# A change to a kernel

A Trainium2 kernel in raw Bass. Each change is traced through the code before it is run; then its result is given, and at the end why.

## The inputs

From the reference program:

~~~python
D_MODEL = 1024
BATCH = 1
SEQ = 1024
DEPTH = 1
PLE_DIM = 256
EXPAND = 2
D_MIX = EXPAND * D_MODEL
D_HGRN = D_MIX // 2
D_FOX = D_MIX - D_HGRN
HGRN_HEAD_DIM = 128
HGRN_HEADS = D_HGRN // HGRN_HEAD_DIM
FOX_HEAD_DIM = 64
FOX_HEADS = D_FOX // FOX_HEAD_DIM
HGRN_CHUNK = 32
FOX_BLOCK = 128
NORM_EPS = 1e-6
D_IN = 4 * D_HGRN + 4 * D_FOX + FOX_HEADS
SPLIT_POINTS = tuple(D_HGRN * j for j in range(1, 5)) + tuple(4 * D_HGRN + D_FOX * j for j in range(1, 5))
DEPTH_2 = 2
GRID_W = 64
CTX_LEN = 256
N_MIXERS = 2
HEAD_DIM = 64
N_HEADS = D_MODEL // HEAD_DIM
A_KV_HEADS = 4
A_GROUPS = N_HEADS // A_KV_HEADS
A_WINDOW = 128
A_BLOCK = 128
A_INNER = N_HEADS * HEAD_DIM
A_KV_DIM = A_KV_HEADS * HEAD_DIM
A_IN_DIM = 2 * A_INNER + 2 * A_KV_DIM
B_KH_MAX = 8
B_KW = 16
B_QW = 16
B_REG_W = 2 * B_KW
B_INNER = N_HEADS * HEAD_DIM
B_IN_DIM = 4 * B_INNER
ROPE_BASE = 10000.0
LN_EPS = 1e-5
NEG_INF = -1e30
DEEPNORM_ALPHA = (2.0 * DEPTH_2) ** 0.25
N_LAYERS_B = DEPTH_2 // 2
def setup_inputs(seed=0):
    out = dict(first_inputs(seed))
    for name, value in second_inputs(seed + 1).items():
        if name != "x":
            out[name + "_2"] = value
    return out
def setup_inputs(seed=0):
    import zlib
    import numpy as np
    out = dict(_drawn_inputs(seed))
    spreads = {}
    factors = {'b_ada_2': 8.0, 'a_sink_2': 45.56, 'b_rel_bias_2': 4.457, 'ctx_2': 2.828}
    for name, (base, spread) in spreads.items():
        noise = np.random.default_rng([zlib.crc32(name.encode()), seed]).standard_normal(out[name].shape)
        drawn = base * np.exp(spread * noise) if base else spread * noise
        out[name] = __import__('jax').numpy.asarray(drawn.astype(out[name].dtype))
    for name, factor in factors.items():
        out[name] = (out[name] * factor).astype(out[name].dtype)
    return out
~~~

## The kernel

This version passes the check below. Parts that the changes do not touch are left out, as marked.

~~~python
from contextlib import ExitStack
import numpy as np
import concourse.bass as bass
from concourse import mybir
F32 = mybir.dt.float32
F32R = mybir.dt.float32r
ALU = mybir.AluOpType
ACT = mybir.ActivationFunctionType
AX = mybir.AxisListType.X
ds = bass.ds
P = 128
T = 1024
D = 1024
C = 256
TC = T + C
KT = D // P
CH = 512
PLE = 256
HG = 8
PAIRS = 8
HD = 64
HGRN_CHUNK = 32
LEVELS = 7
GRID_W = 64
BIG = -1e30
EPS = 1e-6
LN_EPS = 1e-5
ALPHA = (2.0 * 2) ** 0.25
ADA_UNITS = 48
V_NORM, V_GN, V_FINAL, V_LNG, V_LNB, V_BADA, V_LB, V_END = 0, 8, 16, 24, 40, 56, 104, 112
K_ID, K_TRI, K_WIN, K_COL, K_ROW, K_END = 0, 128, 256, 256 + 640, 256 + 640 + 64, 256 + 640 + 64 + 9
U_HGRN = 0
U_FZ = U_HGRN + 4 * HG
U_FOX = U_FZ + 2
U_OUT = U_FOX + 4 * PAIRS
U_PLE = U_OUT + 2 * KT
U_GATE = U_PLE + 2
U_A = U_GATE + KT
U_A_OUT = U_A + 20
U_B = U_A_OUT + KT
U_B_OUT = U_B + 4 * PAIRS
UNITS = U_B_OUT + KT
assert UNITS % 2 == 0
def build_program(nc, a):
    ctx = ExitStack()
    def sb(name, shape, dt=F32, at=None):
        return (at or ctx).enter_context(nc.sbuf_tensor(name, shape, dt))
    def sem(name):
        return ctx.enter_context(nc.semaphore(name))
    with ctx:
        ps = ctx.enter_context(nc.psum_tensor("ps", [P, 8 * CH], F32))
        def bank(b, n=1):
            return ps[:, b * CH:(b + n) * CH]
        h_dram = nc.dram_tensor("residual", [KT, P, TC], F32).ap()
        y_dram = nc.dram_tensor("y_parts", [2, 17, P, TC], F32).ap()
        consts = sb("consts", [P, K_END])
        vecs = sb("vecs", [P, V_END])
        ident = consts[:, K_ID:K_ID + P]
# ... lines 59 to 68 left out
        def whi(slot, k):
            return w_hi[:, slot, k * P:(k + 1) * P]
        def wlo(slot, k):
            return w_lo[:, slot, k * P:(k + 1) * P]
# ... lines 73 to 76 left out
        w_used = sem("w_used")
# ... lines 78 to 86 left out
        def token_means(pe, src, cols, b, k, n=KT):
            for j in range(cols // P):
                mm = pe.matmul(ps[:, b * CH + j:b * CH + j + 1], src[:, j * P:(j + 1) * P], ones_mean[:, 0:1],
                               start=k == 0 and j == 0, stop=k == n - 1 and (j + 1) * P == cols)
            return mm
        def standard_deviations(act, cols, b, eps):
            n = cols // P
            nc.scalar.activation(std[:, 0:n], ps[:, b * CH:b * CH + n], ACT.Sqrt, bias=eps).then_inc(stat_sd, 1)
        def inverse_diagonals(dve, cols, diag, norm):
            n = cols // P
            dve.wait_ge(stat_sd, norm)
            dve.reciprocal(std[:, 0:n], std[:, 0:n])
            dve.drain()
            dve.scalar_tensor_tensor(diag[:, 0:cols].rearrange("p (j t) -> p j t", t=P),
                                     ident.unsqueeze(1).broadcast_to([P, n, P]), float(D),
                                     std[:, 0:n].unsqueeze(2).broadcast_to([P, n, P]), ALU.mult, ALU.mult
                                     ).then_inc(stat_diag, 1)
        def spread_rows(pe, cols, diag, b, norm):
            pe.wait_ge(stat_diag, norm)
            for c in range(0, cols, CH):
                w = min(CH, cols - c)
                mm = pe.matmul(ps[:, b * CH + c:b * CH + c + w], ones_mean[:], diag[:, c:c + w], start=True, stop=True)
            mm.then_inc(stat_row, 1)
# ... lines 110 to 128 left out
        def stream_loads(sp):
            for s in range(2):
                sp.dma_start(raw[:, s, :], a["w_stream"][s]).then_inc(raw_loaded[s], 16)
        def stream_loads_to(sp, n0, n1):
            with sp.Fori(n0 // 2, n1 // 2) as i:
                for s in range(2):
                    sp.wait_ge(w_ready, i * 2 + (s - 1))
                    sp.dma_start(raw[:, s, :], a["w_stream"][ds(i * 2 + s, 1)].rearrange("a p n -> (a p) n")
                                 ).then_inc(raw_loaded[s], 16)
        def split_unit(pool, s):
            zero = small[:, 0:1].broadcast_to([P, KT * P])
            pool.tensor_tensor(w_hi[:, s, :], raw[:, s, :], zero, ALU.add)
            pool.drain()
            pool.tensor_tensor(w_lo[:, s, :], raw[:, s, :], w_hi[:, s, :].bitcast(F32),
                               ALU.subtract).then_inc(w_ready, 1)
        def stream_splits(pool):
            pool.wait_ge(consts_set, 1)
            for s in range(2):
                pool.wait_ge(raw_loaded[s], 16)
                split_unit(pool, s)
            with pool.Fori(1, UNITS // 2) as i:
                for s in range(2):
                    pool.wait_ge(raw_loaded[s], i * 16 + 16)
                    pool.wait_ge(w_used, i * 2 + (s - 1))
                    split_unit(pool, s)
# ... lines 154 to 162 left out
        def norm1_act(act):
            for k in range(KT):
                act.wait_ge(x_loaded[k // 2], 16)
                if k >= 2:
                    act.wait_ge(n1_sum, k - 1)
                nc.scalar.activation(sq1[:, k % 2, :], x_sb[:, k, :], ACT.Square).then_inc(n1_sq, 1)
            act.wait_ge(consts_set, 1)
            act.wait_ge(n1_sum, KT)
            standard_deviations(act, T, 2, small[:, 1:2])
            for k in range(KT):
                act.wait_ge(n1_scaled, k + 1)
                nc.scalar.copy(u_hi[:, k, :], x_sb[:, k, :]).then_inc(n1_hi, 1)
        def norm1_pe(pe):
            pe.wait_ge(consts_set, 1)
            for k in range(KT):
                pe.wait_ge(n1_sq, k + 1)
                token_means(pe, sq1[:, k % 2, :], T, 2, k).then_inc(n1_sum, 1)
            spread_rows(pe, T, diag1, 6, 1)
# ... lines 181 to 189 left out
            def low(k):
                dve.wait_ge(n1_hi, k + 1)
                dve.tensor_tensor(u_lo[:, k, :], x_sb[:, k, :], u_hi[:, k, :].bitcast(F32),
                                  ALU.subtract).then_inc(u_ready, 1)
# ... lines 194 to 257 left out
        def hgrn_pe(pe):
            def turn_outputs(h):
                pe.wait_ge(h_start, 1)
                pe.wait_ge(h_on, h)
                for j in range(8):
                    mm = pe.transpose(ps[:, 6 * CH + j * P:6 * CH + (j + 1) * P], o_n[:, j * P:(j + 1) * P], ident)
                mm.then_inc(h_y, 1)
            with pe.Fori(0, HG) as h:
                n = h * 4 + U_HGRN
                def unit(j, b, waits):
                    project(pe, n + j, j % 2, u_hi, u_lo,
                            [(slice(c * CH, c * CH + CH), bank(b + c), waits if c == 0 else []) for c in range(2)],
                            h_chunk, ready=(lambda k: (u_ready, k + 1)) if j == 0 else None)
# ... lines 271 to 292 left out
                for lv in range(LEVELS):
                    pe.wait_ge(h_sc, h * 8 + max(lv - 2, 0 if lv < 2 else 1))
                    H = 1 << lv
# ... lines 296 to 315 left out
        def hgrn_act(act):
# ... lines 317 to 319 left out
            act.wait_ge(lb_set, 2)
            nc.scalar.activation(lnom[:], lnom[:], ACT.Ln, bias=1.0, scale=-1.0).then_inc(lb_exp, 1)
            def high_part(h):
                act.wait_ge(h_yt, h + 1)
                act.wait_ge(h_spill, h * 32)
                nc.scalar.copy(yh_hi[:], o_n[:]).then_inc(h_hi, 1)
            def spill(h):
                act.wait_ge(h_lo, h + 1)
                for part, src in ((0, yh_hi), (1, yh_lo)):
                    row = y_dram[part, h, :, 0:T] if isinstance(h, int) else (
                        y_dram[part, ds(h, 1), :, 0:T].rearrange("a p t -> (a p) t"))
                    act.dma_start(row, src[:].bitcast(F32)).then_inc(h_spill, 16)
            with act.Fori(0, HG) as h:
# ... lines 333 to 352 left out
                act.wait_ge(w_used, h * 4 + 2)
                nc.scalar.activation(q_t[:], bank(2, 2), ACT.Copy, scale=float(P) ** -0.5).then_inc(h_q, 1)
                spill(h)
                act.wait_ge(h_chunk, h * 4 + 3)
                act.wait_ge(w_used, h * 4 + 3)
                nc.scalar.copy(i_t[:], bank(4, 2)).then_inc(h_it, 1)
                act.wait_ge(h_chunk, h * 4 + 4)
                act.wait_ge(w_used, h * 4 + 4)
                nc.scalar.activation(silu_h[:], bank(0, 2), ACT.Silu).then_inc(h_sg, 1)
                act.wait_ge(h_tr, h * 2 + 1)
                nc.scalar.copy(i_tok[:].rearrange("p j t -> p (j t)"), bank(6, 2)).then_inc(h_tok, 1)
                act.wait_ge(h_tr, h * 2 + 2)
                nc.scalar.copy(k_tok[:].rearrange("p j t -> p (j t)"), bank(6, 2)).then_inc(h_tok, 1)
                for j in range(8):
                    if j % 4 == 0:
# ... lines 368 to 370 left out
                act.drain()
                nc.scalar.activation(ssq[:], ssq[:], ACT.Sqrt, bias=small[:, 1:2], scale=1.0 / P).then_inc(h_sd, 1)
            high_part(HG)
            spill(HG)
        def hgrn_dve(dve):
# ... lines 376 to 390 left out
            def gate_outputs(h):
                dve.wait_ge(h_y, h + 1)
                dve.scalar_tensor_tensor(o_n[:], bank(6, 2), head_vec[:, 0:1], silu_h[:],
                                         ALU.mult, ALU.mult).then_inc(h_yt, 1)
            def low_part(h):
                dve.wait_ge(h_hi, h + 1)
                dve.tensor_tensor(yh_lo[:], o_n[:], yh_hi[:].bitcast(F32), ALU.subtract).then_inc(h_lo, 1)
            with dve.Fori(0, HG) as h:
# ... lines 399 to 423 left out
                for lv in range(LEVELS):
                    H = 1 << lv
# ... lines 426 to 435 left out
                for lv in range(LEVELS):
                    H = 1 << lv
# ... lines 438 to 445 left out
                for lv in range(LEVELS):
                    H = 1 << lv
# ... lines 448 to 455 left out
                def mask_level(lv):
                    dve.wait_ge(h_lv, h * 8 + (lv + 2))
                    dve.tensor_tensor(pairs[:, lv % 2, :].rearrange("p (j t) -> p j t", t=HD),
                                      bank((lv + 2) % 4).rearrange("p (j t) -> p j t", t=HD),
                                      hgrn_masks[:, 0, lv * HD:(lv + 1) * HD].unsqueeze(1).broadcast_to([P, 8, HD]),
                                      ALU.mult).then_inc(h_sc, 1)
                mask_level(0)
                for lv in range(LEVELS):
# ... lines 464 to 466 left out
                    H = 1 << lv
# ... lines 468 to 486 left out
        class Attention:
# ... lines 488 to 518 left out
                def add(group, eng, cost):
                    load[eng] += cost
                    self.place.append(self.copier.count(eng))
                    self.v_place.append(sum(g[0] == "P" for g in self.groups))
                    self.groups.append(group)
                    self.copier.append(eng)
                    self.steps.append(("T", len(self.groups) - 1))
                def value():
                    g = waiting.pop(0)
                    self.steps.append(("V", g))
                    _, u, _, c1 = self.groups[g]
                    if u % 2 and c1 == len(self.blocks[u // 2]["chunks"]):
                        self.steps.append(("O", u // 2))
                        for hf, bs in enumerate(self.halves):
                            if u // 2 == bs[-1]:
                                late.append(hf)
# ... lines 535 to 561 left out
            def first_block(self, bs):
                return min(self.blocks[b]["b"] for b in bs)
            def last_group(self, u):
                return max(g for g, x in enumerate(self.groups) if x[0] == "P" and x[1] == u)
            def all_copied(self, it):
                return [(self.copied[e], it * self.copies[e]) for e in ("act", "dve")]
            def group_copied(self, it, g):
                e = self.copier[g]
                return self.copied[e], it * self.copies[e] + (self.place[g] + 1)
            def pe(self, pe, it, k2a, k2b, v, before):
                for step in self.steps:
# ... lines 573 to 584 left out
                    elif step[0] == "T":
# ... lines 586 to 589 left out
                        if self.groups[g][0] == "P":
# ... lines 591 to 594 left out
                            for c in range(c0, c1):
                                pc, n, _ = self.blocks[u // 2]["chunks"][c]
                                mm = pe.transpose(out[0:n, (c - c0) * P:(c - c0 + 1) * P],
                                                  self.l[:, u % 3, pc:pc + n], ident)
                        else:
                            bs = self.halves[self.groups[g][1]]
                            pe.wait_ge(self.left, it * self.NB + (bs[-1] + 1))
                            for b in bs:
                                i = self.blocks[b]["b"] - self.first_block(bs)
                                mm = pe.transpose(out[:, i * P:(i + 1) * P], self.o_tok[:, b, :], ident)
                        mm.then_inc(self.turned, 1)
                    elif step[0] == "V":
# ... lines 607 to 623 left out
            def act(self, act, it):
                for step in self.steps:
                    if step[0] == "S":
                        u = step[1]
                        w = self.blocks[u // 2]["width"]
                        act.wait_ge(self.shifted, it * self.NA + (u + 1))
                        nc.scalar.activation(self.l[:, u % 3, 0:w], self.l[:, u % 3, 0:w], ACT.Exp, scale=-1.0,
                                             bias=self.nm[:, u, 1:2], accum_out=self.rs[:, u:u + 1]
                                             ).then_inc(self.exped, 1)
                    elif step[0] == "T" and self.copier[step[1]] == "act":
                        self.copy_group(act, it, step[1], nc.scalar.copy)
            def copy_group(self, eng, it, g, copy):
                _, u, c0, c1 = self.groups[g]
                eng.wait_ge(self.turned, it * self.NG + (g + 1))
# ... lines 638 to 642 left out
                if n < P:
                    ins = copy(self.pt[0:n, i % 3, full:full + P], src[0:n, full:full + P])
                if full:
                    ins = copy(self.pt[:, i % 3, 0:full], src[:, 0:full])
                ins.then_inc(self.copied[self.copier[g]], 1)
            def dve(self, dve, it, start, masks):
                start(self.nm[:, :, 0].rearrange("p (b h) -> p b h", h=2))
                dve.drain()
                for step in self.steps:
# ... lines 652 to 667 left out
                    elif step[0] == "T" and self.copier[step[1]] == "dve":
# ... lines 669 to 675 left out
                        dve.tensor_tensor(self.y[:, t0:t0 + n], ps[:, (4 + g % 2) * CH:(4 + g % 2) * CH + n],
                                          self.silu[:, t0:t0 + n], ALU.mult).then_inc(self.copied["dve"], 1)
                    elif step[0] == "O":
                        b = step[1]
# ... lines 680 to 686 left out
            def finish_act(self, act, it, y_index, cols):
                act.wait_ge(self.copied["dve"], (it + 1) * self.copies["dve"])
                act.wait_ge(self.spilled, it * 32)
                nc.scalar.copy(self.y_hi[:], self.y[:]).then_inc(self.hi_done, 1)
                act.wait_ge(self.lo_done, it + 1)
                for part, src in ((0, self.y_hi), (1, self.y_lo)):
                    act.dma_start(y_dram[part, ds(y_index, 1), :, 0:cols].rearrange("a p t -> (a p) t"),
                                  src[:].bitcast(F32)).then_inc(self.spilled, 16)
            def finish_dve(self, dve, it):
                dve.wait_ge(self.hi_done, it + 1)
                dve.tensor_tensor(self.y_lo[:], self.y[:], self.y_hi[:].bitcast(F32),
                                  ALU.subtract).then_inc(self.lo_done, 1)
        def rows_of(hd):
            return slice(hd * HD, hd * HD + HD)
        ph3 = ctx.enter_context(ExitStack())
        def fox_block(b):
            w = (b + 1) * P
            first = max(min(w, CH) if w <= CH else w // 2 // P * P, 2 * P)
            runs = [(CH - first, 0, first)]
            if w > first:
                runs.append((CH, first, w - first))
            return {"b": b, "width": w, "first": CH - first, "runs": runs,
                    "chunks": [(c * P, P, c) for c in range(b + 1)]}
        FOX_ORDER = [4, 7, 5, 6, 3, 0, 2, 1]
# ... lines 711 to 740 left out
        nf_dram = nc.dram_tensor("nf_rows", [16, T], F32).ap()
        def fz_pe(pe):
            pe.wait_ge(h_sc, 8 * HG)
            project(pe, U_FZ, 0, u_hi, u_lo, [(slice(c * CH, c * CH + CH), bank(2 + c), []) for c in range(2)], h_chunk)
            pe.wait_ge(w_ready, U_FZ + 2)
            pe.drain().then_inc(w_used, 1)
        def fz_act_part(act):
# ... lines 748 to 757 left out
            act.drain()
            nc.scalar.activation(nf[r], nf[r], ACT.Exp, scale=-1.0)
            act.drain()
            nc.scalar.activation(nf[r], nf[r], ACT.Ln, bias=1.0).then_inc(fz_act, 1)
# ... lines 762 to 766 left out
        def fz_dve(dve):
            dve.wait_ge(h_spill, 32 * (HG + 1))
            dve.memset(nf_b[0:16, 0, :], 1.0)
            dve.drain().then_inc(area3, 1)
            dve.wait_ge(fz_act, 1)
            r = slice(0, 16)
            dve.scalar_tensor_tensor(nf_t[r], nf_t[r], 0.0, nf[r], ALU.min, ALU.subtract)
            dve.drain()
            dve.tensor_tensor_scan(nf[r], nf_b[r, 0, :], nf_t[r], 0.0, ALU.mult, ALU.subtract)
            dve.drain().then_inc(fz_done, 1)
        def fox_pe(pe):
            with pe.Fori(0, PAIRS) as it:
                n = it * 4 + U_FOX
                def unit(j, b, waits):
                    project(pe, n + j, j % 2, u_hi, u_lo,
                            [(slice(c * CH, c * CH + CH), bank(b + c), waits if c == 0 else []) for c in range(2)],
                            fox.chunk)
# ... lines 784 to 788 left out
                for j in range(8):
                    mm = pe.transpose(ps[:, 4 * CH + j * P:4 * CH + (j + 1) * P], fx_vt[:, j * P:(j + 1) * P], ident)
                mm.then_inc(f_vt, 1)
                fox.pe(pe, it, fx_k2a, fx_k2b, [(fx_v, rows_of(hd)) for hd in range(2)],
# ... lines 793 to 795 left out
        def fox_act(act):
            act.wait_ge(area3, 1)
            with act.Fori(0, PAIRS) as it:
# ... lines 799 to 802 left out
                def load_ada(half):
                    act.wait_ge(ada_done, it * 2 + half)
                    for j in range(3):
                        act.dma_start(ada_w[:, j, :], a["w_ada"][ds(it * 6 + (3 * half + j), 1)
                                                                 ].rearrange("a p n -> (a p) n")
                                      ).then_inc(ada_loaded, 16)
# ... lines 809 to 811 left out
                for hd in range(2):
                    ins = nc.scalar.activation(fox.q2[hd][0:HD, :], bank(0, 2)[rows_of(hd)], ACT.Copy, scale=HD ** -0.5)
                ins.then_inc(f_hi, 1)
                act.wait_ge(fox.chunk, it * 4 + 2)
                act.wait_ge(w_used, it * 4 + (U_FOX + 2))
                for hd in range(2):
                    for half in range(2):
                        ins = nc.scalar.copy(fx_k2a[hd][rows_of(half), :], bank(2, 2)[rows_of(hd)])
                ins.then_inc(f_hi, 1)
                load_ada(1)
                act.wait_ge(fox.chunk, it * 4 + 3)
                act.wait_ge(w_used, it * 4 + (U_FOX + 3))
                nc.scalar.copy(fx_vt[:], bank(4, 2)).then_inc(f_v, 1)
                act.wait_ge(fox.chunk, it * 4 + 4)
                act.wait_ge(w_used, it * 4 + (U_FOX + 4))
                nc.scalar.activation(fox.silu[:], bank(6, 2), ACT.Silu).then_inc(f_g, 1)
                act.wait_ge(f_vt, it + 1)
                nc.scalar.copy(fx_v[:].rearrange("p j t -> p (j t)"), bank(4, 2)).then_inc(f_vc, 1)
                fox.act(act, it)
                fox.finish_act(act, it, it + (1 + HG), T)
# ... lines 832 to 835 left out
                def dot_ada(half):
                    for j in range(3):
                        for i in range(2):
                            k = 6 * half + 2 * j + i
                            dve.wait_ge(ada_loaded, it * 96 + 48 * (half + 1))
                            dve.memset(ada_acc[:, k:k + 1], 0.0)
                            dve.drain()
                            ins = dve.tensor_tensor_reduce(fox.l[:, i, :], ada_w[:, j, :], cond[:, i, :], 1.0,
                                                           ada_acc[:, k:k + 1], ALU.mult, ALU.add,
                                                           ada_acc[:, k:k + 1])
                    ins.then_inc(ada_done, 1)
# ... lines 847 to 867 left out
                def masks(u):
                    b, hd = FOX_ORDER[u // 2], u % 2
                    dve.memset(fox.mark[:, u:u + 1], 0.0)
                    return (([(0, b * P, nf_b[:, hd, 0:b * P])] if b else [])
                            + [(b * P, P, nf_tri[:, hd, b * P:(b + 1) * P])])
# ... lines 873 to 875 left out
        ph4 = ctx.enter_context(ExitStack())
        y_parts = [(sb(f"y_hi{i}", [P, KT, T], F32R, ph4), sb(f"y_lo{i}", [P, KT, T], F32R, ph4)) for i in range(2)]
        h_area = ctx.enter_context(ExitStack())
        h_sb = sb("h_sb", [P, KT, T], at=h_area)
# ... lines 880 to 909 left out
        def two_chunks(b, waits):
            return [(slice(c * CH, c * CH + CH), bank(b + c), waits if c == 0 else []) for c in range(2)]
        def load_hgrn_parts(sp):
            sp.wait_ge(w_used, U_OUT)
            sp.wait_ge(h_spill, 32 * (HG + 1))
            for k in range(KT):
                for part in range(2):
                    sp.dma_start(y_parts[0][part][:, k, :].bitcast(F32), y_dram[part, 1 + k, :, 0:T]
                                 ).then_inc(y4_loaded[0], 16)
        def out1_pe(pe):
            with pe.Fori(0, 2) as i:
                for r in range(2):
                    pe.wait_ge(y4_loaded[r], 16 * 16)
                    for m in range(4):
                        free = [(o_added, i * (m + 1)), (fox.left, PAIRS * fox.NB)] + fox.all_copied(PAIRS)
                        project(pe, i * 8 + (U_OUT + 4 * r + m), m % 2, *y_parts[r],
                                two_chunks(2 * m, [] if r else free), o_chunk, start=r == 0, stop=r == 1)
        def out1_act(act):
            act.wait_ge(fox.spilled, 32 * PAIRS)
            act.wait_ge(fox.valued, PAIRS * fox.NV)
            for k in range(KT):
# ... lines 931 to 939 left out
        def out1_dve(dve):
            with dve.Fori(0, 2) as i:
                for m in range(4):
                    dve.wait_ge(x4_loaded, i * 64 + (32 * (m // 2) + 32))
                    dve.wait_ge(o_chunk, i * 8 + (4 + m + 1))
                    dve.wait_ge(w_used, i * 8 + (U_OUT + 4 + m + 1))
                    dve.tensor_tensor(h_sb[:, ds(i * 4 + m, 1), :].rearrange("p a t -> p (a t)"),
                                      bank(2 * m, 2), x_in[:, m % 2, :], ALU.add).then_inc(o_added, 1)
        def ple_pe(pe):
            pe.wait_ge(p_lo_set, 1)
            for half in range(2):
                for m in range(4):
                    j = 4 * half + m
                    free = [(ple_done, j - 1)] if j >= 2 else [(o_added, KT)]
                    project(pe, U_PLE + half, half, p_hi, p_lo, two_chunks(2 * (m % 2), free), ple_chunk,
                            tiles=(2 * m, 2 * m + 1), last=m == 3)
        def gate_pe(pe):
            pe.wait_ge(h_lo_set, KT)
            pe.wait_ge(ple_done, KT)
            with pe.Fori(0, KT // 2) as i:
                for m in range(2):
                    free = [(g_sig, i * 2 + (m - 1))] if m else [(g_sig, i * 2)]
                    project(pe, i * 2 + (U_GATE + m), m, r_hi, r_lo, two_chunks(2 * m, free), g_chunk)
        def ple_act(act):
            act.wait_ge(w_used, U_OUT + 12)
            for k in range(KT):
                if k == KT - 1:
                    act.wait_ge(o_added, KT)
                    act.wait_ge(p_loaded, 16)
                    nc.scalar.copy(p_hi[:].rearrange("p s t -> p (s t)"), p_in).then_inc(p_hi_set, 1)
                act.wait_ge(o_added, k + 1)
                nc.scalar.copy(r_hi[:, k, :], h_sb[:, k, :]).then_inc(h_hi_set, 1)
            act.wait_ge(p_lo_set, 1)
            act.dma_start(ctx_in[:], a["ctx_t"]).then_inc(ctx_loaded, 16)
            for m in range(KT):
                act.wait_ge(ple_chunk, 2 * (m + 1) - (m + 1) // 4)
                act.wait_ge(w_used, U_PLE + (m + 1) // 4)
                nc.scalar.copy(ple[:, m, :], bank(2 * (m % 2), 2)).then_inc(ple_done, 1)
            with act.Fori(0, KT // 2) as i:
                for m in range(2):
# ... lines 980 to 1011 left out
        n4_h = sem("n4_h")
        h_stored = sem("h_stored")
        ctx_loaded = sem("ctx_loaded")
        def norm4_act(act):
            act.wait_ge(n4_mean, 1)
            standard_deviations(act, T, 4, small[:, 1:2])
        def store_h3(act):
            for k in range(KT):
                act.wait_ge(n4_h, k + 1)
                act.dma_start(h_dram[k, :, 0:T], h_sb[:, k, :]).then_inc(h_stored, 16)
            act.wait_ge(ctx_loaded, 16)
            act.dma_start(h_dram[:, :, T:TC].rearrange("k p t -> p k t"), ctx_in[:]).then_inc(h_stored, 16)
        def norm4_pe(pe):
            pe.wait_ge(n4_acc, KT)
            token_means(pe, acc4, T, 4, 0, 1).then_inc(n4_mean, 1)
            spread_rows(pe, T, diag4, 6, 2)
        def norm4_dve(dve):
            inverse_diagonals(dve, T, diag4, 2)
            dve.wait_ge(stat_row, 2)
        def scale_h3(dve):
            for k in range(KT):
                dve.scalar_tensor_tensor(h_sb[:, k, :], h_sb[:, k, :], vecs[:, V_FINAL + k:V_FINAL + k + 1],
                                         bank(6, 2), ALU.mult, ALU.mult).then_inc(n4_h, 1)
# ... lines 1035 to 1053 left out
        class Layer:
            def __init__(self, l, name, n_out, cols, first=None):
                self.l, self.name, self.n_out, self.cols, self.base = l, name, n_out, cols, l * KT
                self.chunks = [(0, CH), (CH, CH), (T, C)][:3 if cols == TC else 2]
                area = ctx.enter_context(ExitStack())
                self.yh = sb(f"{name}_out_yh", [P, KT, cols], F32R, area)
# ... lines 1060 to 1081 left out
            def span(self, b, waits=(), ctx_waits=()):
                return [(slice(t, t + n), ps[:, b * CH + t:b * CH + t + n],
                         {0: list(waits), T: list(ctx_waits)}.get(t, [])) for t, n in self.chunks]
            def flat(self, b):
                return ps[:, b * CH:b * CH + self.cols]
            def load_parts(self, sp, mixer):
                sp.wait_ge(w_used, self.n_out)
                for k in range(KT):
                    sp.wait_ge(mixer.spilled, 32 * (k + 1 if k == KT - 1 else KT - 1))
                    for part, dst in ((0, self.yh), (1, self.yl)):
                        sp.dma_start(dst[:, k, :].bitcast(F32), y_dram[part, k, :, 0:self.cols]
                                     ).then_inc(self.y_last if k == KT - 1 else self.y_first, 16)
            def pe(self, pe, mixer):
                def ready(k):
                    return ((self.y_last, 32 * (self.l + 1)) if k == KT - 1 else
                            (self.y_first, 32 * (KT - 1) * (self.l + 1)))
# ... lines 1098 to 1113 left out
            def act(self, act, mixer):
                act.wait_ge(mixer.spilled, 32 * PAIRS)
                act.wait_ge(mixer.valued, PAIRS * mixer.NV)
                with act.Fori(0, KT // 2) as i:
# ... lines 1118 to 1128 left out
            def dve(self, dve):
                l = self.l
                dve.memset(self.acc[:], 0.0)
                with dve.Fori(0, KT // 2) as i:
                    for m in range(2):
# ... lines 1134 to 1140 left out
                        if self.cols > T:
                            ins = dve.tensor_scalar(self.tmp[:, 0, T:], ps[:, 3 * m * CH + T:3 * m * CH + TC],
                                                    self.gate[:, m, 1:2], None, ALU.mult)
                        ins.then_inc(self.gated, 1)
# ... lines 1145 to 1152 left out
                for k in range(KT):
                    dve.tensor_tensor(self.h[:, k, :], self.h[:, k, :], self.flat(3), ALU.subtract
                                      ).then_inc(self.centred, 1)
                inverse_diagonals(dve, self.cols, self.diag, 3 + l)
                dve.wait_ge(stat_row, 3 + l)
            def scale(self, dve):
                for k in range(KT):
                    dve.scalar_tensor_tensor(self.h[:, k, 0:T], self.h[:, k, 0:T],
                                             vecs[:, V_LNG + 8 * self.l + k:V_LNG + 8 * self.l + k + 1],
                                             ps[:, 0:T], ALU.mult, ALU.mult).then_inc(self.normed, 1)
        class Modulated:
            def __init__(self, l, name, u, source, rows, first=None):
                self.l, self.u, self.source, self.rows = l, u, source, rows
                self.area = ctx.enter_context(ExitStack())
                self.hi = sb(f"{name}_u_hi", [P, KT, TC], F32R, self.area)
                self.lo = sb(f"{name}_u_lo", [P, KT, TC], F32R, self.area)
                self.base = l * 2 * KT
                if first is None:
                    self.made = sem("u_made")
                    self.hi_set = sem("u_hi_set")
                    self.lo_set = sem("u_lo_set")
                else:
                    self.made, self.hi_set, self.lo_set = first.made, first.hi_set, first.lo_set
            def ready(self, k):
                return self.lo_set, self.base + k + 1
            def ctx_ready(self):
                return self.lo_set, self.base + 2 * KT
            def part(self, i):
                return (slice(0, T), slice(T, TC))[i]
            def act(self, act, i):
                for k in range(KT):
                    s = i * KT + k
                    act.wait_ge(self.made, self.base + s + 1)
                    n = (T, C)[i]
                    nc.scalar.activation(self.hi[:, k, self.part(i)], self.u[:, s % 2, 0:n], ACT.Identity,
                                         bias=mod_shift[:, self.l, k, i:i + 1]).then_inc(self.hi_set, 1)
            def dve(self, dve, i):
                n = (T, C)[i]
                def low(k):
                    s = i * KT + k
                    dve.wait_ge(self.hi_set, self.base + s + 1)
                    dve.scalar_tensor_tensor(self.lo[:, k, self.part(i)], self.u[:, s % 2, 0:n],
                                             mod_shift[:, self.l, k, i:i + 1], self.hi[:, k, self.part(i)].bitcast(F32),
                                             ALU.add, ALU.subtract).then_inc(self.lo_set, 1)
                for k in range(KT):
                    g = mod_g[:, self.l, k, i:i + 1]
                    dve.drain()
                    u, rows = self.u[:, k % 2, 0:n], self.rows(i)
                    if rows is None:
                        ins = dve.tensor_scalar(u, self.source(k, i), g, None, ALU.mult)
                    else:
                        ins = dve.scalar_tensor_tensor(u, self.source(k, i), g, rows, ALU.mult, ALU.mult)
                    ins.then_inc(self.made, 1)
                    if k:
                        low(k - 1)
                low(KT - 1)
        mod_a = Modulated(0, "wa", x_in, lambda k, i: ctx_in[:, k, :] if i else h_sb[:, k, :],
                          lambda i: None if i else bank(6, 2))
        def window_block(b):
            if b >= 8:
                lo, hi = 0, 0
            else:
                lo, hi = max(b - 1, 0), min(b + 2, 8)
            n = (hi - lo) * P
            runs = [(CH - n, lo * P, n)] if n else []
            runs.append((CH, T, C))
            chunks = [(c * P, P, lo + c) for c in range(hi - lo)] + [(n + c * P, P, 8 + c) for c in range(2)]
            return {"b": b, "width": n + C + 1, "first": CH - n, "runs": runs, "chunks": chunks, "lat": n}
        ph6 = ctx.enter_context(ExitStack())
        rope = sb("rope", [P, 2, T], at=ph6)
        wa_k2a = [sb(f"wa_k2a{i}", [P, TC], F32R, ph6) for i in range(2)]
        wa_k2b = [sb(f"wa_k2b{i}", [P, TC], F32R, ph6) for i in range(2)]
        wa_v = sb("wa_v", [P, 10, P], at=ph6)
        nsink = sb("nsink", [P, 16], at=ph6)
        head_sink = sb("head_sink", [P, 2], at=ph6)
        wa = Attention("wa", [window_block(b) for b in range(10)], [[0, 1, 2, 3], [4, 5, 6, 7], [8, 9]],
                       3 * P + C + 1, TC, TC, ph6)
        ph6.close()
        wa_shuf = wa.silu[:, 0:T]
        a_loaded = sem("a_loaded")
        a_set = sem("a_set")
        a_copied = sem("a_copied")
        a_turned = sem("a_turned")
        a_hi = sem("a_hi")
        a_lo = sem("a_lo")
        a_vt = sem("a_vt")
        a_vc = sem("a_vc")
        a_g = sem("a_g")
        def wa_pe(pe):
            with pe.Fori(0, 2) as j:
                def unit(i, b, waits):
                    project(pe, j * 10 + (U_A + i), i % 2, mod_a.hi, mod_a.lo,
                            layer_a.span(b, waits, [mod_a.ctx_ready()]), wa.chunk, ready=mod_a.ready)
                unit(0, 0, [(wa.shifted, j * (4 * wa.NA))])
                unit(1, 3, wa.all_copied(j * 4))
                pe.wait_ge(n4_h, KT)
                pe.wait_ge(a_copied, j * 6 + 2)
                for t in range(10):
                    mm = pe.transpose(ps[:, t * P:(t + 1) * P], wa.y[:, t * P:(t + 1) * P], ident)
                mm.then_inc(a_vt, 1)
                for g in range(4):
                    it = j * 4 + g
                    unit(2 + 2 * g, 0, [(wa.shifted, it * wa.NA), (a_vc, j + 1)])
                    unit(3 + 2 * g, 3, wa.all_copied(it))
                    wa.pe(pe, it, [wa_k2a[g // 2]] * 2, [wa_k2b[g // 2]] * 2, [(wa_v, rows_of(g // 2))] * 2,
                          {("S", 0): [(a_lo, j * 5 + (g + 2))],
                           ("S", 1): [(a_g, it + 1)]})
        def load_tables(act):
            act.dma_start(rope[:], a["rope"]).then_inc(a_loaded, 16)
            act.dma_start(nsink[:], a["a_sink"].broadcast_to([P, 16])).then_inc(a_loaded, 16)
        def wa_act(act):
            with act.Fori(0, 2) as j:
                def copied(i, b, scale=1.0):
                    act.wait_ge(wa.chunk, j * 20 + 2 * (i + 1))
                    act.wait_ge(w_used, j * 10 + (U_A + i + 1))
                    return nc.scalar.activation(wa.y[:], layer_a.flat(b), ACT.Copy, scale=scale
                                                ).then_inc(a_copied, 1)
                copied(0, 0)
                act.wait_ge(a_turned, j * 5 + 1)
                for kk in range(2):
                    for half in range(2):
                        ins = nc.scalar.copy(wa_k2a[kk][rows_of(half), :], wa.y[rows_of(kk), :])
                ins.then_inc(a_hi, 1)
                act.wait_ge(a_lo, j * 5 + 1)
                copied(1, 3)
                act.wait_ge(a_vt, j + 1)
                vt = ps[:, 0:TC].rearrange("p (j t) -> p j t", t=P)
                nc.scalar.copy(wa_v[:], vt).then_inc(a_vc, 1)
                for g in range(4):
                    it = j * 4 + g
                    copied(2 + 2 * g, 0, HD ** -0.5)
                    act.wait_ge(a_turned, j * 5 + (g + 2))
                    act.wait_ge(h_stored, 16 * (KT + 1))
                    for hd in range(2):
                        ins = nc.scalar.copy(wa.q2[hd][rows_of(hd), :], wa.y[rows_of(hd), :])
                    ins.then_inc(a_hi, 1)
                    act.wait_ge(wa.chunk, j * 20 + 2 * (4 + 2 * g))
                    act.wait_ge(w_used, j * 10 + (U_A + 4 + 2 * g))
                    nc.scalar.activation(wa.silu[:], layer_a.flat(3), ACT.Silu).then_inc(a_g, 1)
                    wa.act(act, it)
                    wa.finish_act(act, it, it, TC)
        def wa_dve(dve):
            dve.wait_ge(a_loaded, 32)
            dve.tensor_scalar(nsink[:], nsink[:], -1.0, None, ALU.mult)
            dve.drain().then_inc(a_set, 1)
            with dve.Fori(0, 2) as j:
                def rotate(i, n, it):
                    dve.drain()
                    dve.wait_ge(wa.turned, it * wa.NG)
                    dve.wait_ge(a_copied, j * 6 + i)
                    dve.tensor_copy(head_sink[:], nsink[:, ds(n, 2)])
                    dve.stream_shuffle(wa_shuf, wa.y[:, 0:T], [(x + 16) % 32 for x in range(32)])
                    dve.drain()
                    dve.tensor_tensor(wa.y[:, 0:T], wa.y[:, 0:T], rope[:, 0, :], ALU.mult)
                    dve.tensor_tensor(wa_shuf, wa_shuf, rope[:, 1, :], ALU.mult)
                    dve.drain()
                    dve.tensor_tensor(wa.y[:, 0:T], wa.y[:, 0:T], wa_shuf, ALU.add).then_inc(a_turned, 1)
                rotate(1, j * 8, j * 4)
                dve.wait_ge(a_hi, j * 5 + 1)
                for kk in range(2):
                    r = rows_of(kk)
                    for half in range(2):
                        ins = dve.tensor_tensor(wa_k2b[kk][rows_of(half), :], wa.y[r, :],
                                                wa_k2a[kk][r, :].bitcast(F32), ALU.subtract)
                ins.then_inc(a_lo, 1)
                for g in range(4):
                    it = j * 4 + g
                    rotate(3 + g, it * 2, it)
                    dve.wait_ge(a_hi, j * 5 + (g + 2))
                    for hd in range(2):
                        r = rows_of(hd)
                        ins = dve.tensor_tensor(wa.q2[hd][rows_of(1 - hd), :], wa.y[r, :],
                                                wa.q2[hd][r, :].bitcast(F32), ALU.subtract)
                    ins.then_inc(a_lo, 1)
                    dve.drain()
                    def masks(u):
                        blk = wa.blocks[u // 2]
                        b, n, w = blk["b"], blk["lat"], blk["width"]
                        dve.tensor_copy(wa.l[:, u % 3, w - 1:w], head_sink[:, u % 2:u % 2 + 1])
                        win = consts[:, K_WIN:K_WIN + 3 * P + C]
                        if b == 7:
                            return [(0, n, win[:, 0:n]), (n, C, win[:, 3 * P:])]
                        return [(0, n + C, win[:, 3 * P - n:])]
                    dve.wait_ge(h_stored, 16 * (KT + 1))
                    wa.dve(dve, it, lambda nm: dve.tensor_copy(nm, head_sink[:].unsqueeze(1).broadcast_to([P, 10, 2])),
                           masks)
                    wa.finish_dve(dve, it)
        mod_a.area.close()
        layer_a = Layer(0, "la", U_A_OUT, TC)
        mod_b = Modulated(1, "nb", layer_a.u, lambda k, i: layer_a.h[:, k, T:TC] if i else layer_a.h[:, k, 0:T],
                          lambda i: ps[:, T:TC] if i else ps[:, 0:T], mod_a)
        def near_block(b):
            rs = min(max(2 * b - 4, 0), 8)
            n = (9 if 2 <= b <= 5 else 8) * GRID_W
            chunks = [(c * P, P, 8 + c) for c in range(2)]
            chunks += [(C + c * P, min(P, n - c * P), rs // 2 + c) for c in range((n + P - 1) // P)]
            return {"b": b, "width": C + n, "first": 0, "chunks": chunks, "first_row": rs - 2 * b,
                    "runs": [(0, T, C), (C, rs * GRID_W, CH - C), (CH, rs * GRID_W + CH - C, n + C - CH)]}
        ph7 = ctx.enter_context(ExitStack())
        nb_k2a = [sb(f"nb_k2a{i}", [P, TC], F32R, ph7) for i in range(2)]
        nb_k2b = [sb(f"nb_k2b{i}", [P, TC], F32R, ph7) for i in range(2)]
        nb_v = sb("nb_v", [P, 10, P], at=ph7)
        nb = Attention("nb", [near_block(b) for b in range(8)], [[0, 1, 2, 3], [4, 5, 6, 7]],
# ... lines 1356 to 1359 left out
        mod_b.area.close()
        nb_vt = nb.l[:].rearrange("p s w -> p (s w)")[:, 0:TC]
        b_loaded = sem("b_loaded")
        b_hi = sem("b_hi")
# ... lines 1364 to 1367 left out
        b_g = sem("b_g")
        layer_b = Layer(1, "lb", U_B_OUT, T, layer_a)
        def nb_pe(pe):
            with pe.Fori(0, PAIRS) as it:
                n = it * 4 + U_B
                project(pe, n, 0, mod_b.hi, mod_b.lo, two_chunks(6, [(nb.left, it * nb.NB)]), nb.chunk,
                        ready=mod_b.ready)
                project(pe, n + 1, 1, mod_b.hi, mod_b.lo, layer_a.span(3, nb.all_copied(it), [mod_b.ctx_ready()]),
                        nb.chunk)
                project(pe, n + 2, 0, mod_b.hi, mod_b.lo, layer_a.span(0, [(nb.shifted, it * nb.NA),
                                         (layer_a.normed, KT)]), nb.chunk)
                project(pe, n + 3, 1, mod_b.hi, mod_b.lo, two_chunks(6, [(b_lo, it * 2 + 1)]), nb.chunk)
                pe.wait_ge(b_lo, it * 2 + 2)
                pe.wait_ge(b_v, it + 1)
                for t in range(10):
                    mm = pe.transpose(ps[:, 3 * CH + t * P:3 * CH + (t + 1) * P], nb_vt[:, t * P:(t + 1) * P], ident)
                mm.then_inc(b_vt, 1)
                nb.pe(pe, it, nb_k2a, nb_k2b, [(nb_v, rows_of(hd)) for hd in range(2)],
                      {("S", 1): [(b_vc, it + 1)],
                       ("V", 0): [(b_g, it + 1)]})
        def nb_act(act):
            with act.Fori(0, PAIRS) as it:
# ... lines 1390 to 1392 left out
                for hd in range(2):
                    ins = nc.scalar.activation(nb.q2[hd][0:HD, :], bank(6, 2)[rows_of(hd)], ACT.Copy, scale=HD ** -0.5)
                ins.then_inc(b_hi, 1)
                act.wait_ge(nb.chunk, it * 6 + 3)
                act.wait_ge(w_used, it * 4 + (U_B + 2))
                for hd in range(2):
                    for half in range(2):
                        ins = nc.scalar.copy(nb_k2a[hd][rows_of(half), :], layer_a.flat(3)[rows_of(hd)])
                ins.then_inc(b_hi, 1)
                act.wait_ge(b_stored, 16 * KT)
# ... lines 1403 to 1406 left out
                act.wait_ge(w_used, it * 4 + (U_B + 3))
                nc.scalar.copy(nb_vt, layer_a.flat(0)).then_inc(b_v, 1)
                act.wait_ge(nb.chunk, it * 6 + 6)
                act.wait_ge(w_used, it * 4 + (U_B + 4))
                nc.scalar.activation(nb.silu[:], bank(6, 2), ACT.Silu).then_inc(b_g, 1)
                act.wait_ge(b_vt, it + 1)
                nc.scalar.copy(nb_v[:].rearrange("p j t -> p (j t)"), layer_a.flat(3)).then_inc(b_vc, 1)
                nb.act(act, it)
                nb.finish_act(act, it, it, T)
        def nb_dve(dve):
            with dve.Fori(0, PAIRS) as it:
# ... lines 1418 to 1423 left out
                for hd in range(2):
                    for half in range(2):
                        ins = dve.tensor_tensor(nb_k2b[hd][rows_of(half), :], layer_a.flat(3)[rows_of(hd)],
                                                nb_k2a[hd][0:HD, :].bitcast(F32), ALU.subtract)
                ins.then_inc(b_lo, 1)
# ... lines 1429 to 1442 left out
                def masks(u):
                    blk, hd = nb.blocks[u // 2], u % 2
                    dve.memset(nb.mark[:, u:u + 1], 0.0)
                    if 2 <= blk["b"] <= 5:
                        return [(0, blk["width"], nb_mid[:, hd, :])]
                    c0 = (blk["first_row"] + 6) * GRID_W
                    return [(0, C, nb_mid[:, hd, 0:C]), (C, CH, nb_bias[:, hd, c0:c0 + CH])]
# ... lines 1450 to 1453 left out
        def store_a(act):
            for k in range(KT):
                act.wait_ge(layer_a.normed, k + 1)
                act.dma_start(h_dram[k, :, 0:T], layer_a.h[:, k, 0:T]).then_inc(b_stored, 16)
        def store_b(act):
            for k in range(KT):
                act.wait_ge(layer_b.normed, KT + k + 1)
                nc.scalar.activation(layer_b.h[:, k, :], layer_b.h[:, k, :], ACT.Identity,
                                     bias=vecs[:, V_LNB + KT + k:V_LNB + KT + k + 1])
                act.drain()
                act.dma_start(a["out"][k], layer_b.h[:, k, :]).then_inc(out_stored, 16)
            act.wait_ge(out_stored, 16 * KT)
        block = ctx.enter_context(nc.Block())
        @block.sync
        def _(sp):
# ... lines 1469 to 1475 left out
            stream_loads_to(sp, U_OUT + 2, U_A_OUT + 2)
            layer_a.load_parts(sp, wa)
            stream_loads_to(sp, U_A_OUT + 2, U_B_OUT + 2)
            layer_b.load_parts(sp, nb)
            stream_loads_to(sp, U_B_OUT + 2, UNITS)
        @block.gpsimd
        def _(pool):
            stream_splits(pool)
        @block.scalar
        def _(act):
# ... lines 1486 to 1496 left out
            wa_act(act)
            layer_a.act(act, wa)
            mod_b.act(act, 0)
            store_a(act)
# ... lines 1501 to 1505 left out
        def _(pe):
# ... lines 1507 to 1514 left out
            wa_pe(pe)
            layer_a.pe(pe, wa)
            nb_pe(pe)
            layer_b.pe(pe, nb)
        @block.vector
        def _(dve):
# ... lines 1521 to 1532 left out
            wa_dve(dve)
            layer_a.dve(dve)
            mod_b.dve(dve, 0)
            layer_a.scale(dve)
            mod_b.dve(dve, 1)
            nb_dve(dve)
            layer_b.dve(dve)
            layer_b.scale(dve)
def _tiles(v):
    return v.reshape(-1, P).T
def _unit(w, c0, width=P):
    cols = w[:, c0:c0 + width]
    if cols.shape[1] < width:
        cols = np.concatenate([cols, np.zeros((w.shape[0], width - cols.shape[1]), w.dtype)], 1)
    return cols.reshape(-1, P, width).transpose(1, 0, 2).reshape(P, -1)
def lay_out(x, p, norm_w, w_in, fox_fb, hgrn_gn, hgrn_lb_logits, w_out, w_ple, w_ple_gate, final_norm_w,
# ... lines 1549 to 1551 left out
    wa, wao, wb, wbo = a_w_in_2[0], a_w_out_2[0], b_w_in_2[0], b_w_out_2[0]
# ... lines 1553 to 1575 left out
    for lv in range(LEVELS):
        H = 1 << lv
# ... lines 1578 to 1625 left out
def kernel(**inputs):
    from concourse import bacc
    from concourse.bass_utils import run_bass_kernel_spmd
    arrays = {f"in_{k}": v for k, v in lay_out(**{k: np.asarray(v) for k, v in inputs.items()}).items()}
    nc = bacc.Bacc("TRN2", target_bir_lowering=False, num_devices=1)
    tensors = {k[3:]: nc.dram_tensor(k, v.shape, mybir.dt.from_np(v.dtype), kind="ExternalInput").ap()
               for k, v in arrays.items()}
    tensors["out"] = nc.dram_tensor("out_t", (KT, P, T), F32, kind="ExternalOutput").ap()
    build_program(nc, tensors)
    out = run_bass_kernel_spmd(nc, [arrays], core_ids=[0]).results[0]["out_t"]
    return np.ascontiguousarray(out.reshape(1, D, T).transpose(0, 2, 1))
~~~

## The check

Each version is built for the chip and then run in the instruction-level simulator with its race detector on. The run must end, and the outputs must be finite and agree with the reference within bounds. A version can fail by a data race, a semaphore race, a deadlock, NaN or inf, wrong values, a read of memory that it has not written, or a refusal by the build. The simulator fills memory that was never written with NaN and refuses most reads of bytes that still belong to an earlier tile.

## Change 1, to the kernel above

~~~diff
--- before.py
+++ after.py
@@ -1228,6 +1228,7 @@
         wa = Attention("wa", [window_block(b) for b in range(10)], [[0, 1, 2, 3], [4, 5, 6, 7], [8, 9]],
                        3 * P + C + 1, TC, TC, ph6)
         ph6.close()
+        wa_vt = wa.y_lo[:].bitcast(F32)
         wa_shuf = wa.silu[:, 0:T]
         a_loaded = sem("a_loaded")
         a_set = sem("a_set")
@@ -1248,7 +1249,7 @@
                 pe.wait_ge(n4_h, KT)
                 pe.wait_ge(a_copied, j * 6 + 2)
                 for t in range(10):
-                    mm = pe.transpose(ps[:, t * P:(t + 1) * P], wa.y[:, t * P:(t + 1) * P], ident)
+                    mm = pe.transpose(ps[:, t * P:(t + 1) * P], wa_vt[:, t * P:(t + 1) * P], ident)
                 mm.then_inc(a_vt, 1)
                 for g in range(4):
                     it = j * 4 + g
@@ -1262,22 +1263,22 @@
             act.dma_start(nsink[:], a["a_sink"].broadcast_to([P, 16])).then_inc(a_loaded, 16)
         def wa_act(act):
             with act.Fori(0, 2) as j:
-                def copied(i, b, scale=1.0):
+                def copied(i, b, scale=1.0, to=wa.y[:]):
                     act.wait_ge(wa.chunk, j * 20 + 2 * (i + 1))
                     act.wait_ge(w_used, j * 10 + (U_A + i + 1))
-                    return nc.scalar.activation(wa.y[:], layer_a.flat(b), ACT.Copy, scale=scale
+                    return nc.scalar.activation(to, layer_a.flat(b), ACT.Copy, scale=scale
                                                 ).then_inc(a_copied, 1)
                 copied(0, 0)
+                act.wait_ge(wa.spilled, j * (32 * 4))
+                copied(1, 3, to=wa_vt)
+                act.wait_ge(a_vt, j + 1)
+                nc.scalar.copy(wa_v[:], ps[:, 0:TC].rearrange("p (j t) -> p j t", t=P)).then_inc(a_vc, 1)
                 act.wait_ge(a_turned, j * 5 + 1)
                 for kk in range(2):
                     for half in range(2):
                         ins = nc.scalar.copy(wa_k2a[kk][rows_of(half), :], wa.y[rows_of(kk), :])
                 ins.then_inc(a_hi, 1)
                 act.wait_ge(a_lo, j * 5 + 1)
-                copied(1, 3)
-                act.wait_ge(a_vt, j + 1)
-                vt = ps[:, 0:TC].rearrange("p (j t) -> p j t", t=P)
-                nc.scalar.copy(wa_v[:], vt).then_inc(a_vc, 1)
                 for g in range(4):
                     it = j * 4 + g
                     copied(2 + 2 * g, 0, HD ** -0.5)
~~~

### Trace

1. The hunks.
   - New name `wa_vt = wa.y_lo[:].bitcast(F32)`: a view of the low-part spill buffer.
   - `wa_pe`: the ten V transposes read `wa_vt` instead of `wa.y`; output `ps[:, 0:1280]`, banks 0 to 2.
   - `copied` takes `to`, defaulting to `wa.y[:]`.
   - `wa_act`: a new wait `wa.spilled >= j * 128`; V's copy goes to `wa_vt`; that copy, the `a_vt` wait and the `wa_v` copy move ahead of the `a_turned` wait. The old copies after `a_lo` are deleted.

2. Shape and type. `layer_a.flat(3)` is `ps[:, 1536:2816]`, so 1280 fp32 columns. `finish_dve` subtracts into `y_lo` from `wa.y[:]`, and `finish_act` stores `src[:]` into a row of `cols = TC` columns, so `y_lo` also has 1280 columns. The ScalarE write is fp32 into SBUF. The transposes get fp32 data and the same `ident` as before. Bitcasts between F32R and F32 already occur in `src[:].bitcast(F32)`. The default `to=wa.y[:]` is bound inside the loop body, where `wa` exists. The operands are legal on the printed evidence.

3. Do the `a_copied` counts still name the right copies? In j = 0, K's copy gives 1, V's copy gives 2, and the four Q copies give 3 to 6. In j = 1 they give 7, 8 and 9 to 12. `rotate(1, ...)` waits for `j * 6 + 1`, which is K. PE waits for `j * 6 + 2`, which is V. `rotate(3 + g, ...)` waits for 3 to 6, then 9 to 12. Only ScalarE increments it, and the order K, V, Q is unchanged, so each wait still identifies its producer.

4. Could the earlier position make a cycle in j = 0? ScalarE makes the K copy, needs `wa.spilled >= 0`, then needs projections 0 and 1. PE's `unit(1, 3, wa.all_copied(0))` waits for nothing from this loop. PE next needs `n4_h >= 8`, incremented by `scale_h3` before `wa_dve`, and `a_copied >= 2`. It turns V and raises `a_vt` to 1. ScalarE copies `wa_v`, raises `a_vc`, and only then needs `a_turned >= 1`. VectorE's rotation needs `a_copied >= 1` and `a_loaded`, neither dependent on the moved V copy. `a_hi`, `a_lo` and the first Q follow.
   In j = 1, K needs chunk 22; PE's first unit waits for all four earlier iterations to be shifted. The second waits for their copies. `wa.spilled >= 128` is exactly four iterations of two DMAs at 16. Those DMAs were issued by `finish_act` before the loop came round, so no issuer is stuck behind the wait. No cycle appears.

5. Is `y_lo` free when j = 1 writes it? `finish_dve` wrote it for iteration 3, and `finish_act` waited for `lo_done >= 4` before issuing the DMAs. The wait for 128 means all eight completed in full; on the DMA ordering the Trainium skill says that the full increment establishes landed data, whereas an intermediate count does not. Here 128 is the total of everything issued, so later DMAs cannot supply the missing counts. Both reads and the earlier writer are behind the new write.

6. Is V safe in `y_lo` until it has been turned? The next writer is `finish_dve` for `it = j * 4`. That iteration waits for `hi_done`, which ScalarE raises after `a_vt`: ScalarE stopped at `a_vt >= j + 1` before copying `wa_v`. The last transpose posts `a_vt`. The Trainium skill's TensorE page states that matmuls complete in program order, so that one increment covers ten transposes. The write cannot overtake the reads.

7. Does removing V from `wa.y` leave K overwritten early? ScalarE's first Q copy into `wa.y` comes after `a_lo >= j * 5 + 1`. VectorE raises that after its last K subtraction, itself behind `a_hi`, which follows ScalarE's K reads. PE no longer reads `wa.y` here. For j = 0, g = 0, the sequence is K rotate, `a_hi` 1, `a_lo` 1, Q copy 3. In the last group, j = 1, g = 3, the Q copy is number 12; it follows `finish_act` of iteration 6, which waited for `lo_done >= 7`.

8. PSUM. The transposes overwrite banks 0 to 2 after `a_copied >= j * 6 + 2`. The K copy read those banks and is the earlier ScalarE copy, so the FIFO and the later increment cover it. `wa_v` is read from banks 0 to 2 after `a_vt`; `unit(2, 0)` waits for `a_vc >= j + 1` before rewriting them. `unit(3, 3)` follows the same PE wait, and V's bank-3 read precedes `a_vc`. During V's turn VectorE rotates K purely in SBUF. No bank meets two engines unordered.

9. `wa_v` is rewritten earlier in j = 1. Its old readers are the value matmuls of iteration 3, ahead of the new transposes on PE. The `a_vt` wait carries their completion. The first V matmul after it is behind `unit(2, ...)`, which waits for `a_vc`. Nothing reads a half-written copy.

10. First use in j = 0: does another tensor still use these bytes? Previously `y_lo` was first written in `finish_dve`, after `dve.wait_ge(h_stored, 16 * (KT + 1))`. Now the write precedes the `h_stored` waits on both ScalarE and VectorE. The stores read `h_sb` and `ctx_in`, so an overlay would race with their DMAs. `n4_h` orders VectorE's reads of both, but not the DMA reads. `wa.y`, `wa_shuf`, `wa_k2a`, `wa_k2b` and `wa_v` are written before `h_stored` too, so part of the area lies clear of `h_sb`. Whether `y_lo` lies in that part depends on allocation order in `Attention.__init__` and on areas in omitted lines. The printed lines do not establish an overlap.

11. Weighing. The semaphore counts, spill reuse, PSUM handoffs and K lifetime all close. The riskiest new access is V's write into `y_lo`: its reuse is closed by `act.wait_ge(wa.spilled, j * (32 * 4))`, while its first write keeps the layout doubt of step 10. If that doubt proves real, a data race with `store_h3` would come first. On what is printed, the forecast is a pass with reduced confidence.

Verdict before the run: it passes the check (chance of passing: 62 in 100).

### Result

The version failed with a data race.

~~~text
RaceCondition: Single-core race (core 0)
WRITE(wa_y_lo) without proper synchronization with prior op READ(h_sb) that updates h_stored to 128, but this WRITE only waited on h_stored >= 0. The prior op is SDMA packets on HWDGE queue of Activation (qActDynamicHW) engines 0,1,2,3,4,5,6,7,8,9,10,11,12,13,14,15 (#138 on engine 0).
Prior Instruction I-922 : ACT DMACopy wait:S[n4_h]>=8 out=[dt.float32@residual_set+1146880:[[1280, 128], [1, 1024]]] in=[dt.float32@h_sb_set+7168:[[8192, 128], [1, 1024]]] queue=qActDynamicHW mode=Copy oob_is_err=True cce_op=AluOpType.bypass single_packet=False ant_dge_precooked=True  update:S[h_stored]+=16
Current Instruction I-950 : ACT Activation wait:S[w_used]>=R[Activation_tmp_947] out=[dt.float32@wa_y_lo_set:[[1280, 128], [1, 1280]]] in=[dt.float32@ps_set+1536:[[4096, 128], [1, 1280]], 0, 1, 0] func=ActivationFunctionType.Copy  update:S[a_copied]++1
~~~

## Trying a fix

Step 10 found this: the message puts `wa_y_lo` over `h_sb`. I-950 is V's copy, I-922 the store of `k = 7` taking `h_stored` to 128. The copy waits for none of it; it needs the full 144, which also covers the `ctx_in` store.

~~~diff
--- before.py
+++ after.py
@@ -1270,4 +1270,5 @@
                                                 ).then_inc(a_copied, 1)
                 copied(0, 0)
+                act.wait_ge(h_stored, 16 * (KT + 1))
                 act.wait_ge(wa.spilled, j * (32 * 4))
                 copied(1, 3, to=wa_vt)
~~~

All nine stores count 9 * 16 = 144, so the wait puts V's first write behind every DMA read of the overlaid bytes. The stores wait only for `n4_h` and `ctx_loaded`, and ScalarE issues them before this copy, so no cycle arises; in j = 1 the count already stands. VectorE's reads are ordered through `n4_h`. The remaining risk is another overlay set in a left-out line, which seems small. Chance of passing: 89 in 100.

The patched version passed the check.

The run confirms that a wait for all nine stores ahead of V's copy clears the race, and that it brings no deadlock; the patched version was not run on a chip. The patch cures the fault and keeps the early V turn. In j = 0 it gives up any overlap of the stores with that turn and with the K copies behind it. That ScalarE issues all nine stores first rests on left-out lines.

## Why change 1 failed

Issuing a DMA does not wait for its read, so `store_h3` and `wa_act` standing on one engine orders nothing between them; `h_stored` does. Before the change, `wa_y_lo` was first written by `finish_dve`, behind VectorE's own `h_stored` wait.

A chip is exposed too. The Trainium skill's DMA page gives the full completion count as the sign that a DMA has finished; without it V can replace residual values before the store reads them.

The trace in hindsight. Step 10 reached the right place and the right pair, the V write against `store_h3`, then left it open because "the printed lines do not establish an overlap". Step 11 kept the doubt, named this race as the first failure to expect, and still forecast a pass.

The printed code weighed the other way. ScalarE held `act.wait_ge(h_stored, 16 * (KT + 1))` before writing `wa.q2`, and VectorE held the same wait before `wa.dve` and `finish_dve`. Neither reads `h_dram` there in the printed lines, so those waits most likely guard bytes of the wa area still being stored. The diff moved the first write of `y_lo` from behind such a guard to ahead of it. That makes the race the likelier reading, though the overlap of `wa_y_lo` with `h_sb` is settled only by the message.

Step 5 settles the reuse of `y_lo` for j = 1 and holds. The `wa.spilled` wait is 0 at j = 0 and orders nothing there. The patched version adds the missing wait beside it.

To carry over. When a change gives a buffer an earlier first write, list the waits that stood before its old first write, ask which of them could guard its bytes, and check that each of those, or another order as strong, still precedes the new one. A completion wait on a DMA whose data the waiter never uses is a sign that it guards reused memory.
